# A change to a kernel

A Trainium2 kernel in Tile for eight cores. Each change is traced through the code before it is run; then its result is given, and at the end why.

## The inputs

From the reference program:

~~~python
D_MODEL = 1024
BATCH = 1
SEQ = 1024
DEPTH = 1
D_MIX = D_MODEL
POOL_WINDOWS = (2, 4, 8, 16)
POOL_GROUPS = len(POOL_WINDOWS)
POOL_CH = 64
POOL_WIDTH = POOL_GROUPS * POOL_CH
MAX_WIN = max(POOL_WINDOWS)
HGRN_WIDTH = D_MIX - POOL_WIDTH
HGRN_HEAD_DIM = 128
HGRN_HEADS = HGRN_WIDTH // HGRN_HEAD_DIM
CHUNK = 64
D_FF = 4 * D_MODEL
RMS_EPS = 1e-5
IN_WIDTH = POOL_WIDTH + 4 * HGRN_WIDTH
kernel_name = "hymba_pool_hgrn2_hybrid"
_drawn_inputs = setup_float32
def setup_float32(seed: int = 0) -> dict:
    key = jax.random.key(0)
    ks = jax.random.split(key, 12)
    f32 = jnp.float32
    x = jax.random.normal(ks[0], (BATCH, SEQ, D_MODEL), f32)
    norm_mix_g = 1.0 + 0.05 * jax.random.normal(ks[1], (DEPTH, D_MODEL), f32)
    w_in = jax.random.normal(ks[2], (DEPTH, D_MODEL, IN_WIDTH), f32) * D_MODEL ** -0.5
    pool_w = jax.random.normal(ks[3], (DEPTH, POOL_GROUPS, POOL_CH, POOL_CH), f32) * POOL_CH ** -0.5
    pool_scale = 1.0 + 0.1 * jax.random.normal(ks[4], (DEPTH, POOL_WIDTH), f32)
    hgrn_lb_logits = 0.5 * jax.random.normal(ks[5], (DEPTH, HGRN_WIDTH), f32)
    hgrn_norm_g = 1.0 + 0.05 * jax.random.normal(ks[6], (DEPTH, HGRN_WIDTH), f32)
    w_out = jax.random.normal(ks[7], (DEPTH, D_MIX, D_MODEL), f32) * D_MIX ** -0.5
    norm_mlp_g = 1.0 + 0.05 * jax.random.normal(ks[8], (DEPTH, D_MODEL), f32)
    w_up = jax.random.normal(ks[9], (DEPTH, D_MODEL, D_FF), f32) * D_MODEL ** -0.5
    w_down = jax.random.normal(ks[10], (DEPTH, D_FF, D_MODEL), f32) * D_FF ** -0.5
    final_norm_g = 1.0 + 0.05 * jax.random.normal(ks[11], (D_MODEL,), f32)
    return {"x": x, "norm_mix_g": norm_mix_g, "w_in": w_in, "pool_w": pool_w,
            "pool_scale": pool_scale, "hgrn_lb_logits": hgrn_lb_logits,
            "hgrn_norm_g": hgrn_norm_g, "w_out": w_out, "norm_mlp_g": norm_mlp_g,
            "w_up": w_up, "w_down": w_down, "final_norm_g": final_norm_g}
def setup_float32(seed=0):
    import zlib
    import numpy as np
    out = dict(_drawn_inputs(seed))
    spreads = {}
    factors = {}
    for name, (base, spread) in spreads.items():
        noise = np.random.default_rng([zlib.crc32(name.encode()), seed]).standard_normal(out[name].shape)
        drawn = base * np.exp(spread * noise) if base else spread * noise
        out[name] = __import__('jax').numpy.asarray(drawn.astype(out[name].dtype))
    for name, factor in factors.items():
        out[name] = (out[name] * factor).astype(out[name].dtype)
    return out
def setup_inputs():
    return {k: jnp.asarray(v).astype(jnp.bfloat16) for k, v in setup_float32(0).items()}
~~~

## The kernel

This version passes the check below. Lines that stand in the diff are not repeated here, as marked.

~~~python
import ml_dtypes
import numpy as np
import concourse.bass as bass
from concourse import mybir
from concourse.libnrt import (
    PhysicalAddress,
    get_dma_mask_from_physical,
    logical_to_physical_core_id,
)
BF = mybir.dt.bfloat16
F32 = mybir.dt.float32
ACT = mybir.ActivationFunctionType
OP = mybir.AluOpType
POOL_ENG = mybir.EngineType.Pool
EPS = 1e-5
def input_shard_spec():
    return {
        "x": (None, ("core_a", "core_b"), None),
        "pool_w": (None, "hbm", None, None),
        "pool_scale": (None, "hbm"),
        "hgrn_norm_g": (None, "hbm"),
        "w_up": (None, None, "hbm"),
        "w_down": (None, "hbm", None),
    }
def _level_masks():
    s = np.arange(128)[:, None]
    j = np.arange(64)[None, :]
    cols = []
    for l in range(7):
        m = 1 << l
        cols.append((s // (2 * m) == j // m) & (s % (2 * m) < m))
    return np.concatenate(cols, axis=1).astype(ml_dtypes.bfloat16)
def _core_table():
    t = np.zeros((8, 128, 32), np.float32)
    for r in range(8):
        tg, c = r // 2, r % 2
        for j in range(3):
            live = 1.0 if j < tg else 0.0
            t[r, :, j] = live
            t[r, :, 3 + j] = 1.0 - live
        t[r, :, 6] = 1.0 if tg > 0 else 0.0
        win = np.where(np.arange(128) < 64, (2, 8)[c], (4, 16)[c])
        for k, w in enumerate((2, 4, 8, 16)):
            t[r, :, 7 + k] = win >= w
        t[r, :, 11] = 1.0 / win
# ... lines 46 to 51 stand in the diff
    return PhysicalAddress.from_phys(phys), get_dma_mask_from_physical(arm.pa.phys, phys)
def _bits(mask):
    return bin(mask).count("1")
def _low_bits(mask, n):
    picked = [e for e in range(16) if mask >> e & 1][:n]
    assert len(picked) == n
    return sum(1 << e for e in picked)
def kernel(tc, ins, outs):
    nc = tc.nc
    out = outs[0]
    masks_d = nc.inline_tensor(_level_masks(), name="level_masks")
    ident_d = nc.inline_tensor(np.eye(128).astype(ml_dtypes.bfloat16), name="ident")
    table_d = nc.inline_tensor(_core_table(), name="core_table")
    with (
        tc.sbuf_pool(name="wts", bufs=1) as wp,
# ... lines 67 to 72 stand in the diff
        xt = ap.tile([128, 2, 1024], BF, name="xt")
        xv = ins["x"][0].rearrange("(t p) d -> p t d", p=128)
        for t in range(2):
            nc.sync.dma_start(out=xt[:, t], in_=xv[:, t])
        ident = wp.tile([128, 128], BF, name="ident_sb")
# ... lines 78 to 83 stand in the diff
        wv = ins["w_in"][0].rearrange("(k p) c -> p k c", p=128)
        def load_in(dst, base, width):
            nc.sync.dma_start(
                out=w_in[:, :, dst : dst + width], in_=wv[:, :, bass.ds(c_sp * width + base, width)]
# ... lines 88 to 118 stand in the diff
            out=w_out[:, 1:4],
            in_=ins["w_out"][0, bass.ds(c_sp * 384 + 256, 384), :].rearrange("(k p) n -> p k n", p=128),
# ... lines 121 to 181 stand in the diff
                nc.tensor.matmul(
# ... lines 183 to 213 stand in the diff
            for h in range(3):
                nc.tensor.matmul(
                    ps[:, h], KT[:, h * 2 + c], V[:, c, h * 128 : h * 128 + 128], start=True, stop=True
                )
# ... lines 218 to 236 stand in the diff
                peers = [(tg, *_peer(arm, tg * 2 + me % 2)) for tg in range(4)]
                for tg, pa, mask in sorted(peers, key=lambda q: _bits(q[2])):
                    mine = _low_bits(mask & ~taken, 4)
                    taken |= mine
                    sends.append(
                        bass.RemoteDMATransfer(
                            dma_engine_mask=mine,
                            srcs=[pay[:]],
                            dsts=[bass.Dst(got[:, me // 2], rid=pa.rid, pnc=pa.pnc, write_sem=s_state.sem)],
                            alu_op=bass.HOSTGEN_ALU_COPY,
# ... lines 247 to 288 stand in the diff
                for h in range(3):
                    tok = slice(c * 128, c * 128 + 128)
                    nc.tensor.matmul(ps[:, h], K0[:, h, tok], qr[:, h, tok], start=True, stop=True)
                dg = mp.tile([128, 3, 128], BF, name=f"dg{c}")
                nc.vector.tensor_tensor(
                    dg[:], ps[:], ident[:].unsqueeze(1).broadcast_to([128, 3, 128]), OP.mult
# ... lines 295 to 316 stand in the diff
            cur = uP
# ... lines 318 to 358 stand in the diff
                first = True
                for c in range(2):
                    tok = slice(c * 128, c * 128 + 128)
                    nc.tensor.matmul(
                        ps[:, tok], V[:, c, hs], Dg[c][:, h], start=first, stop=False, skip_group_check=True
                    )
                    first = False
                    for l in range(7):
                        m = 1 << l
                        dst = ps[:, tok].rearrange("p (b two m) -> p b two m", two=2, m=m)[:, :, 1]
                        nc.tensor.matmul(
                            dst, V[:, c, hs], A[h][c][:, l].rearrange("p (b m) -> p b m", m=m),
                            start=False, stop=False, skip_group_check=True,
                        )
# ... lines 373 to 429 stand in the diff
                for k in range(8):
                    nc.tensor.matmul(
                        ps[:], w_up[:, k, f * 128 : f * 128 + 128], h2T[:, k], start=(k == 0), stop=(k == 7)
                    )
# ... lines 434 to 460 stand in the diff
                        cc.wait_inc(semf, 64, acquire=[fin[t][:]])
        late.__exit__(None, None, None)
        ov = out[0].rearrange("(g t p) d -> p g t d", g=4, t=2)
        for t in range(2):
            nc.sync.dma_start(
                out=ov[:, :, t], in_=fin[t][:].rearrange("p g a b -> p g (a b)"), cond=(pid == 0)
            )
~~~

## The check

Each version is built for the chip and then run in the instruction-level simulator with its race detector on. The run must end, and the outputs must be finite and agree with the reference within bounds. A version can fail by a data race, a semaphore race, a deadlock, NaN or inf, wrong values, a read of memory that it has not written, or a refusal by the build. The simulator fills memory that was never written with NaN and refuses most reads of bytes that still belong to an earlier tile. Tile gives a tile its slot at its first write; tiles of one tag take their slots in the order in which the code first writes them, while other ready work may be reordered; a deadlock over slots is found when the kernel is built.

## Change 1, to the kernel above

~~~diff
--- before.py
+++ after.py
@@ -46,6 +46,11 @@
         for i in range(16):
             t[r, :, 16 + i] = 1.0 / (np.minimum(i + 1, win) if tg == 0 else win)
     return t
+def _gate(tc, dma, inst, why):
+    tc.add_manual_dep(
+        dma.ins, inst.ins.name,
+        mybir.DependencyInfo(mybir.DependencyClass.Sync, mybir.DependencyReason.DATA), reason=why,
+    )
 def _peer(arm, rank):
     base = arm.logical - arm.logical % 8
     phys = logical_to_physical_core_id(base + rank, arm.node_id_4, trn_type="TRN2")
@@ -67,6 +72,9 @@
         tc.sbuf_pool(name="act", bufs=1) as ap,
         tc.sbuf_pool(name="rot", bufs=2) as rp,
         tc.psum_pool(name="psum", bufs=8) as pp,
+        tc.manual_schedule(
+            engines={mybir.EngineType.PE, mybir.EngineType.Activation, mybir.EngineType.DVE, POOL_ENG}
+        ),
     ):
         def bank(shape, dt=F32, name="ps"):
             return pp.tile(shape, dt, name=name, tag="ps")
@@ -78,6 +86,7 @@
         nc.scalar.dma_start(out=ident[:], in_=ident_d[:, :])
         gmix = wp.tile([128, 8], BF, name="gmix")
         nc.scalar.dma_start(out=gmix[:], in_=ins["norm_mix_g"].rearrange("o (k p) -> p (o k)", p=128))
+        nc.scalar.preload_act_table_set("sigmoid_and_others")
         pid = nc.sync.partition_id()
         c_sp = nc.sync.snap(pid & 1)
         w_in = wp.tile([128, 8, 1664], BF, name="w_in_sb")
@@ -88,31 +97,34 @@
             )
         F_, V_, Q_, G_, P_ = 0, 384, 768, 1152, 1536
         load_in(F_, 1024, 384)
+        load_in(Q_, 256, 384)
         load_in(P_, 0, 128)
         load_in(V_, 1792, 384)
+        load_in(G_, 2560, 384)
         table = wp.tile([128, 32], F32, name="table")
         pid_pl = nc.gpsimd.partition_id()
         nc.gpsimd.dma_start(out=table[:], in_=table_d[bass.ds(pid_pl, 1), :, :].rearrange("o p f -> p (o f)"))
+        tb = table
         masks = wp.tile([128, 7, 64], BF, name="masks")
         nc.gpsimd.dma_start(out=masks[:], in_=masks_d[:, :].rearrange("p (l j) -> p l j", l=7))
         pscale = wp.tile([128, 1], BF, name="pscale")
         nc.gpsimd.dma_start(out=pscale[:], in_=ins["pool_scale"].rearrange("o p -> p o"))
-        pscale32 = wp.tile([128, 1], F32, name="pscale32")
-        nc.gpsimd.tensor_copy(pscale32[:], pscale[:])
         ghn = wp.tile([128, 3], BF, name="ghn")
         nc.gpsimd.dma_start(out=ghn[:], in_=ins["hgrn_norm_g"].rearrange("o (k p) -> p (o k)", p=128))
         gmlp = wp.tile([128, 8], BF, name="gmlp")
         nc.gpsimd.dma_start(out=gmlp[:], in_=ins["norm_mlp_g"].rearrange("o (k p) -> p (o k)", p=128))
         pw = wp.tile([128, 128], BF, name="pw")
-        nc.gpsimd.memset(pw[:], 0.0)
+        nc.vector.memset(pw[:], 0.0)
         for g in range(2):
             nc.gpsimd.dma_start(out=pw[g * 64 : g * 64 + 64, g * 64 : g * 64 + 64], in_=ins["pool_w"][0, g])
         eps = wp.tile([128, 1], F32, name="eps")
         nc.vector.memset(eps[:], EPS)
+        mhalf = wp.tile([128, 1], F32, name="mhalf")
+        nc.vector.memset(mhalf[:], -0.5)
         ones = wp.tile([128, 128], BF, name="ones")
-        nc.gpsimd.memset(ones[:], 1.0)
-        load_in(Q_, 256, 384)
-        load_in(G_, 2560, 384)
+        nc.vector.memset(ones[:], 1.0)
+        c_dv = nc.vector.snap(nc.vector.partition_id())
+        halo_slot = nc.gpsimd.snap((pid_pl >> 1) + 3 & 3)
         w_out = wp.tile([128, 4, 1024], BF, name="w_out_sb")
         nc.sync.dma_start(out=w_out[:, 0], in_=ins["w_out"][0, bass.ds(c_sp * 128, 128), :])
         nc.sync.dma_start(
@@ -121,61 +133,85 @@
         )
         w_up = wp.tile([128, 8, 2048], BF, name="w_up_sb")
         uv = ins["w_up"][0].rearrange("(k p) c -> p k c", p=128)
-        for h in range(4):
-            nc.sync.dma_start(out=w_up[:, :, h * 512 : h * 512 + 512], in_=uv[:, :, h * 512 : h * 512 + 512])
         dv = ins["w_down"][0].rearrange("(k p) n -> p k n", p=128)
         w_down = [wp.tile([128, 8, 1024], BF, name="w_down_lo"), None]
-        def load_down(half):
-            for h in range(2):
-                k = half * 8 + h * 4
-                nc.sync.dma_start(out=w_down[half][:, h * 4 : h * 4 + 4], in_=dv[:, k : k + 4])
-        load_down(0)
         gfin = wp.tile([128, 1024], BF, name="gfin")
-        nc.sync.dma_start(out=gfin[:], in_=ins["final_norm_g"][:].unsqueeze(0).broadcast_to([128, 1024]))
-        def rms_rows(src, junk):
-            ss = rp.tile([128, 1], F32, name="ss")
-            nc.scalar.activation(junk if isinstance(junk, bass.AP) else junk[:], src, ACT.Square, accum_out=ss[:])
+        def load_up(h, after):
+            hs = slice(h * 512, h * 512 + 512)
+            _gate(tc, nc.sync.dma_start(out=w_up[:, :, hs], in_=uv[:, :, hs]), after, "exchange first")
+        def load_down(half, h, after):
+            k = half * 8 + h * 4
+            dma = nc.sync.dma_start(out=w_down[half][:, h * 4 : h * 4 + 4], in_=dv[:, k : k + 4])
+            _gate(tc, dma, after, "exchange first")
+        def sum_sq(src, junk, on_act, ss):
+            if on_act:
+                nc.scalar.activation(junk, src, ACT.Square, scale=1.0 / 32, accum_out=ss)
+            else:
+                nc.vector.scalar_tensor_tensor(junk, src, 1.0 / 1024, src, OP.mult, OP.mult, accum_out=ss)
+        def rstd(ss, more=None):
             rs = rp.tile([128, 1], F32, name="rs")
-            nc.scalar.activation(rs[:], ss[:], ACT.Sqrt, scale=1.0 / 1024, bias=eps[:])
-            nc.vector.reciprocal(rs[:], rs[:])
+            if more is None:
+                nc.gpsimd.tensor_scalar(rs[:], ss, EPS, None, OP.add)
+            else:
+                nc.gpsimd.scalar_tensor_tensor(rs[:], ss, EPS, more, OP.add, OP.add)
+            nc.gpsimd.tensor_tensor(rs[:], rs[:], mhalf[:], OP.pow)
             return rs
-        def norm_transpose(src, t, gain, dstT):
-            hn = rp.tile([128, 1024], BF, name="hn")
-            rs = rms_rows(src, hn)
-            nc.vector.tensor_scalar(hn[:], src, rs[:], None, OP.mult)
+        def transpose_in(hn, t, gain, dstT):
             ps = bank([128, 8, 128], BF)
             for k in range(8):
                 nc.tensor.transpose(ps[:, k], hn[:, k * 128 : k * 128 + 128], ident[:])
             cols = slice(t * 128, t * 128 + 128)
+            nd = 5
             nc.vector.tensor_tensor(
-                dstT[:, :, cols], ps[:], gain[:].unsqueeze(2).broadcast_to([128, 8, 128]), OP.mult
-            )
+                dstT[:, :nd, cols], ps[:, :nd], gain[:, :nd].unsqueeze(2).broadcast_to([128, nd, 128]), OP.mult
+            )
+            for k in range(nd, 8):
+                nc.scalar.activation(dstT[:, k, cols], ps[:, k], ACT.Copy, scale=gain[:, k : k + 1])
         mix = tc.sbuf_pool(name="mix", bufs=1)
         mp = mix.__enter__()
+        gmix32 = wp.tile([128, 8], F32, name="gmix32")
+        gmlp32 = wp.tile([128, 8], F32, name="gmlp32")
+        pscale32 = wp.tile([128, 1], F32, name="pscale32")
         hT = mp.tile([128, 8, 256], BF, name="hT")
-        for t in range(2):
-            norm_transpose(xt[:, t], t, gmix, hT)
-        def proj_T(off, n=1):
-            ps = bank([128, n, 256])
-            for i in range(n):
-                for k in range(8):
-                    nc.tensor.matmul(
-                        ps[:, i], w_in[:, k, off + i * 128 : off + i * 128 + 128], hT[:, k],
-                        start=(k == 0), stop=(k == 7),
-                    )
+        hns, rss = [], []
+        for t in range(2):
+            hn = rp.tile([128, 1024], BF, name="hn")
+            ss = rp.tile([128, 1], F32, name="ss")
+            sum_sq(xt[:, t], hn[:], t == 0, ss[:])
+            hns.append(hn)
+            rss.append(rstd(ss[:]))
+        nc.scalar.copy(gmix32[:], gmix[:])
+        for t in range(2):
+            nc.vector.tensor_scalar(hns[t][:], xt[:, t], rss[t][:], None, OP.mult)
+        for t in range(2):
+            transpose_in(hns[t], t, gmix32, hT)
+        nc.gpsimd.tensor_copy(pscale32[:], pscale[:])
+        nc.gpsimd.tensor_copy(gmlp32[:], gmlp[:])
+        def proj_T(off):
+            ps = bank([128, 256])
+            for k in range(8):
+                nc.tensor.matmul(
+                    ps[:], w_in[:, k, off : off + 128], hT[:, k], start=(k == 0), stop=(k == 7)
+                )
             return ps
         T0 = mp.tile([128, 3, 256], F32, name="T0")
         K0 = mp.tile([128, 3, 256], BF, name="K0")
         for h in range(3):
             ps = proj_T(F_ + h * 128)
-            nc.scalar.activation(T0[:, h], ps[:, 0], ACT.Sigmoid)
-            nc.scalar.activation(K0[:, h], ps[:, 0], ACT.Sigmoid, scale=-1.0)
+            nc.scalar.activation(T0[:, h], ps[:], ACT.Sigmoid)
+            nc.scalar.activation(K0[:, h], ps[:], ACT.Sigmoid, scale=-1.0)
+        qr = mp.tile([128, 3, 256], BF, name="qr")
+        Q0 = mp.tile([128, 3, 256], BF, name="Q0")
+        for h in range(3):
+            ps = proj_T(Q_ + h * 128)
+            sg = rp.tile([128, 256], BF, name="sg")
+            nc.scalar.activation(sg[:], ps[:], ACT.Sigmoid)
+            nc.vector.tensor_tensor(qr[:, h], ps[:], sg[:], OP.mult)
         pay = ap.tile([128, 404], BF, name="pay")
         uP = mp.tile([128, 16 + 256], BF, name="uP")
-        ps = proj_T(P_)
-        nc.scalar.copy(uP[:, 16:272], ps[:, 0])
-        nc.gpsimd.tensor_copy(pay[:, 388:404], uP[:, 256:272])
+        psP = proj_T(P_)
         V = mp.tile([128, 2, 384], BF, name="V")
+        psV = []
         for t in range(2):
             ps = bank([128, 384])
             for k in range(8):
@@ -183,31 +219,46 @@
                     ps[:], hT[:, k, t * 128 : t * 128 + 128], w_in[:, k, V_ : V_ + 384],
                     start=(k == 0), stop=(k == 7),
                 )
-            nc.scalar.copy(V[:, t], ps[:])
-        Ts, Ks = [T0], [K0]
+            psV.append(ps)
+        def blocks(x, m):
+            return x[:].rearrange("p h t -> p (h t)").rearrange("p (b two m) -> p b two m", two=2, m=m)
+        Ts, Ks, Qs = [T0], [K0], [Q0]
         for l in range(7):
-            m, nb = 1 << l, 768 >> (l + 1)
-            Tl = Ts[l][:].rearrange("p h t -> p (h t)").rearrange("p (b two) -> p b two", two=2)
-            src = Ks[l][:].rearrange("p h t -> p (h t)").rearrange("p (b two m) -> p b two m", two=2, m=m)
-            Kn = mp.tile([128, 3, 256], BF, name=f"K{l + 1}")
-            dst = Kn[:].rearrange("p h t -> p (h t)").rearrange("p (b two m) -> p b two m", two=2, m=m)
-            nc.vector.tensor_tensor(
-                dst[:, :, 0], src[:, :, 0], Tl[:, :, 1:2].broadcast_to([128, nb, m]), OP.mult
-            )
-            nc.scalar.copy(dst[:, :, 1], src[:, :, 1])
+            Tl = blocks(Ts[l], 1)
             Tn = mp.tile([128, 3, 256 >> (l + 1)], F32, name=f"T{l + 1}")
-            nc.vector.tensor_tensor(
-                Tn[:].rearrange("p h t -> p (h t)"), Tl[:, :, 0], Tl[:, :, 1], OP.mult
-            )
-            Ks.append(Kn)
+            nc.gpsimd.tensor_tensor(
+                Tn[:].rearrange("p h t -> p (h t)"), Tl[:, :, 0, 0], Tl[:, :, 1, 0], OP.mult
+            )
             Ts.append(Tn)
         T7 = Ts[7]
+        def climb(X, l, side, name):
+            m, nb = 1 << l, 768 >> (l + 1)
+            src, Tl = blocks(X[l], m), blocks(Ts[l], 1)
+            Xn = mp.tile([128, 3, 256], BF, name=f"{name}{l + 1}")
+            dst = blocks(Xn, m)
+            nc.scalar.copy(dst[:, :, 1 - side], src[:, :, 1 - side])
+            nc.vector.tensor_tensor(
+                dst[:, :, side], src[:, :, side], Tl[:, :, 1 - side].broadcast_to([128, nb, m]), OP.mult
+            )
+            X.append(Xn)
+        for l in range(7):
+            climb(Ks, l, 0, "K")
+            if l == 2:
+                nc.scalar.copy(uP[:, 16:272], psP[:])
+            if l == 3:
+                nc.vector.tensor_tensor(Q0[:], qr[:], T0[:], OP.mult)
+        for t in range(2):
+            nc.scalar.copy(V[:, t], psV[t][:])
+        nc.gpsimd.tensor_copy(pay[:, 388:404], uP[:, 256:272])
+        nc.gpsimd.tensor_tensor(pay[:, 384:387], T7[:, :, 0], T7[:, :, 1], OP.mult)
+        nc.gpsimd.memset(pay[:, 387:388], 0.0)
         ps = bank([128, 6, 128], BF)
         for h in range(3):
             for c in range(2):
                 nc.tensor.transpose(ps[:, h * 2 + c], Ks[7][:, h, c * 128 : c * 128 + 128], ident[:])
         KT = mp.tile([128, 6, 128], BF, name="KT")
         nc.scalar.copy(KT[:], ps[:])
+        climb(Qs, 0, 1, "Q")
         U = []
         for c in range(2):
             ps = bank([128, 3, 128])
@@ -218,19 +269,18 @@
             U.append(ps)
         U0 = mp.tile([128, 3, 128], BF, name="U0")
         nc.scalar.copy(U0[:], U[0][:])
+        climb(Qs, 1, 1, "Q")
         for h in range(3):
             nc.vector.scalar_tensor_tensor(
                 pay[:, h * 128 : h * 128 + 128], U0[:, h], T7[:, h, 1:2], U[1][:, h], OP.mult, OP.add
             )
-        nc.vector.tensor_tensor(pay[:, 384:387], T7[:, :, 0], T7[:, :, 1], OP.mult)
-        nc.gpsimd.memset(pay[:, 387:388], 0.0)
         got = ap.tile([128, 4, 404], BF, name="got")
         oth = [ap.tile([128, 1024], BF, name=f"oth{t}") for t in range(2)]
         dth = [ap.tile([128, 1024], BF, name=f"dth{t}") for t in range(2)]
         fin = [ap.tile([128, 4, 2, 512], BF, name=f"fin{t}") for t in range(2)]
         shared = [got[:], *(b[:] for b in oth), *(b[:] for b in dth), *(b[:] for b in fin)]
-        with tc.collective(replica_groups=[list(range(8))], shared_outs=shared, sems=7) as cc:
-            s_state, s_o0, s_o1, s_d0, s_d1, s_f0, s_f1 = cc.sems
+        with tc.collective(replica_groups=[list(range(8))], shared_outs=shared, sems=8) as cc:
+            s_state, s_o0, s_o1, s_d0, s_d1, s_d2, s_f0, s_f1 = cc.sems
             for arm in tc.SwitchCoreId([POOL_ENG], n=512):
                 me = arm.logical % 8
                 taken, sends = 0, []
@@ -247,42 +297,36 @@
                         )
                     )
                 cc.remote_dma_fused(sends)
+            sent = nc.gpsimd.memset(rp.tile([1, 1], F32, name="sent")[:], 0.0)
+            for h in range(4):
+                load_up(h, sent)
+            for h in range(2):
+                load_down(0, h, sent)
             cc.wait_inc(s_state, 16, acquire=[got[:]])
-            qr = mp.tile([128, 3, 256], BF, name="qr")
-            Q0 = mp.tile([128, 3, 256], BF, name="Q0")
-            for h in range(3):
-                ps = proj_T(Q_ + h * 128)
-                sg = rp.tile([128, 256], BF, name="sg")
-                nc.scalar.activation(sg[:], ps[:, 0], ACT.Sigmoid)
-                nc.vector.tensor_tensor(qr[:, h], ps[:, 0], sg[:], OP.mult)
-            nc.vector.tensor_tensor(Q0[:], qr[:], T0[:], OP.mult)
+            A = [[None, None] for _ in range(3)]
+            sc = [[bank([128, 7, 64]) for c in range(2)] for h in range(3)]
+            def scores(l):
+                m = 1 << l
+                for h in range(3):
+                    for c in range(2):
+                        tok = slice(c * 128, c * 128 + 128)
+                        rhs = Qs[l][:, h, tok].rearrange("p (b two m) -> p b two m", two=2, m=m)[:, :, 1]
+                        nc.tensor.matmul(
+                            sc[h][c][:, l].rearrange("p (b m) -> p b m", m=m), Ks[l][:, h, tok], rhs,
+                            start=True, stop=True,
+                        )
+            scores(0)
+            scores(1)
+            for l in range(2, 7):
+                climb(Qs, l, 1, "Q")
+                scores(l)
+            Q8 = mp.tile([128, 3, 128], BF, name="Q8")
             G1 = mp.tile([128, 3, 256], BF, name="G1")
             for h in range(3):
-                ps = proj_T(G_ + h * 128)
-                sg = rp.tile([128, 256], BF, name="sg")
-                nc.scalar.activation(sg[:], ps[:, 0], ACT.Sigmoid)
-                nc.vector.scalar_tensor_tensor(
-                    G1[:, h], ps[:, 0], ghn[:, h : h + 1], sg[:], OP.mult, OP.mult
-                )
-            Qs = [Q0]
-            for l in range(7):
-                m, nb = 1 << l, 768 >> (l + 1)
-                Tl = Ts[l][:].rearrange("p h t -> p (h t)").rearrange("p (b two) -> p b two", two=2)
-                src = Qs[l][:].rearrange("p h t -> p (h t)").rearrange("p (b two m) -> p b two m", two=2, m=m)
-                Qn = mp.tile([128, 3, 256], BF, name=f"Q{l + 1}")
-                dst = Qn[:].rearrange("p h t -> p (h t)").rearrange("p (b two m) -> p b two m", two=2, m=m)
-                nc.vector.tensor_tensor(
-                    dst[:, :, 1], src[:, :, 1], Tl[:, :, 0:1].broadcast_to([128, nb, m]), OP.mult
-                )
-                nc.scalar.copy(dst[:, :, 0], src[:, :, 0])
-                Qs.append(Qn)
-            Q8 = mp.tile([128, 3, 256], BF, name="Q8")
-            nc.scalar.copy(Q8[:, :, 0:128], Qs[7][:, :, 0:128])
-            for h in range(3):
-                nc.vector.tensor_scalar(
-                    Q8[:, h, 128:256], Qs[7][:, h, 128:256], T7[:, h, 0:1], None, OP.mult
-                )
-            A = [[None, None] for _ in range(3)]
+                for c in range(2):
+                    a = mp.tile([128, 7, 64], BF, name=f"A{h}{c}")
+                    nc.vector.tensor_tensor(a[:], sc[h][c][:], masks[:], OP.mult)
+                    A[h][c] = a
             Dg = []
             for c in range(2):
                 ps = bank([128, 3, 128])
@@ -295,22 +339,37 @@
                 )
                 Dg.append(dg)
             for h in range(3):
-                for c in range(2):
-                    ps = bank([128, 7, 64])
-                    tok = slice(c * 128, c * 128 + 128)
-                    for l in range(7):
-                        m = 1 << l
-                        rhs = Qs[l][:, h, tok].rearrange("p (b two m) -> p b two m", two=2, m=m)[:, :, 1]
-                        nc.tensor.matmul(
-                            ps[:, l].rearrange("p (b m) -> p b m", m=m), Ks[l][:, h, tok], rhs,
-                            start=True, stop=True,
-                        )
-                    a = mp.tile([128, 7, 64], BF, name=f"A{h}{c}")
-                    nc.vector.tensor_tensor(a[:], ps[:], masks[:], OP.mult)
-                    A[h][c] = a
-            tb = table
-            halo_slot = nc.vector.snap((nc.vector.partition_id() >> 1) + 3 & 3)
-            nc.vector.tensor_scalar(
+                ps = proj_T(G_ + h * 128)
+                sg = rp.tile([128, 256], BF, name="sg")
+                nc.scalar.activation(sg[:], ps[:], ACT.Sigmoid)
+                nc.vector.scalar_tensor_tensor(
+                    G1[:, h], ps[:], ghn[:, h : h + 1], sg[:], OP.mult, OP.mult
+                )
+            nc.scalar.preload_act_table_set("natural_log_exp_and_others")
+            nc.gpsimd.tensor_tensor(
+                Q8[:], Qs[7][:, :, 128:256], T7[:, :, 0:1].broadcast_to([128, 3, 128]), OP.mult
+            )
+            wj = mp.tile([128, 3, 3], F32, name="wj")
+            dp = mp.tile([128, 3, 3], F32, name="dp")
+            for j in (1, 2):
+                nc.gpsimd.tensor_scalar(
+                    dp[:, j], got[:, j, 384:387], tb[:, j : j + 1], tb[:, 3 + j : 4 + j], OP.mult, OP.add
+                )
+            nc.gpsimd.tensor_tensor(dp[:, 0], dp[:, 1], dp[:, 2], OP.mult)
+            nc.gpsimd.tensor_scalar(wj[:, 0], dp[:, 0], tb[:, 0:1], None, OP.mult)
+            nc.gpsimd.tensor_scalar(wj[:, 1], dp[:, 2], tb[:, 1:2], None, OP.mult)
+            nc.gpsimd.tensor_copy(wj[:, 2], tb[:, 2:3].broadcast_to([128, 3]))
+            S = mp.tile([128, 3, 384], F32, name="S")
+            Sb = mp.tile([128, 3, 128], BF, name="Sb")
+            for j in range(3):
+                nc.gpsimd.tensor_tensor(
+                    S[:, j].rearrange("p (h v) -> p h v", h=3),
+                    got[:, j, 0:384].rearrange("p (h v) -> p h v", h=3),
+                    wj[:, j].unsqueeze(2).broadcast_to([128, 3, 128]), OP.mult,
+                )
+            nc.gpsimd.tensor_tensor(S[:, 0], S[:, 0], S[:, 1], OP.add)
+            nc.gpsimd.tensor_tensor(Sb[:].rearrange("p h v -> p (h v)"), S[:, 0], S[:, 2], OP.add)
+            nc.gpsimd.tensor_scalar(
                 uP[:, 0:16], got[:, bass.ds(halo_slot, 1), 388:404].rearrange("p o f -> p (o f)"),
                 tb[:, 6:7], None, OP.mult,
             )
@@ -318,41 +377,19 @@
             for k, w in enumerate((1, 2, 4, 8)):
                 nxt = mp.tile([128, 272], F32, name=f"win{k}", tag="win", bufs=2)
                 lo = 2 * w - 1
-                nc.vector.scalar_tensor_tensor(
+                nc.gpsimd.scalar_tensor_tensor(
                     nxt[:, lo:272], cur[:, lo - w : 272 - w], tb[:, 7 + k : 8 + k], cur[:, lo:272], OP.mult, OP.add
                 )
                 cur = nxt
             pT = mp.tile([128, 256], BF, name="pT")
             edge = mp.tile([128, 16], F32, name="edge")
-            nc.vector.tensor_tensor(edge[:], cur[:, 16:32], tb[:, 16:32], OP.mult)
-            nc.vector.tensor_tensor(pT[:, 0:16], edge[:], uP[:, 16:32], OP.subtract)
-            nc.vector.scalar_tensor_tensor(
+            nc.gpsimd.tensor_tensor(edge[:], cur[:, 16:32], tb[:, 16:32], OP.mult)
+            nc.gpsimd.tensor_tensor(pT[:, 0:16], edge[:], uP[:, 16:32], OP.subtract)
+            nc.gpsimd.scalar_tensor_tensor(
                 pT[:, 16:256], cur[:, 32:272], tb[:, 11:12], uP[:, 32:272], OP.mult, OP.subtract
             )
             yT = ap.tile([128, 4, 256], BF, name="yT")
-            ps = bank([128, 256])
-            nc.tensor.matmul(ps[:], pw[:], pT[:], start=True, stop=True)
-            nc.scalar.activation(yT[:, 0], ps[:], ACT.Copy, scale=pscale32[:])
-            wj = mp.tile([128, 3, 3], F32, name="wj")
-            dp = mp.tile([128, 3, 3], F32, name="dp")
-            for j in (1, 2):
-                nc.vector.tensor_scalar(
-                    dp[:, j], got[:, j, 384:387], tb[:, j : j + 1], tb[:, 3 + j : 4 + j], OP.mult, OP.add
-                )
-            nc.vector.tensor_tensor(dp[:, 0], dp[:, 1], dp[:, 2], OP.mult)
-            nc.vector.tensor_scalar(wj[:, 0], dp[:, 0], tb[:, 0:1], None, OP.mult)
-            nc.vector.tensor_scalar(wj[:, 1], dp[:, 2], tb[:, 1:2], None, OP.mult)
-            S = mp.tile([128, 3, 128], F32, name="S")
-            Sb = mp.tile([128, 3, 128], BF, name="Sb")
-            for h in range(3):
-                hs = slice(h * 128, h * 128 + 128)
-                nc.vector.tensor_scalar(S[:, h], got[:, 0, hs], wj[:, 0, h : h + 1], None, OP.mult)
-                nc.vector.scalar_tensor_tensor(
-                    S[:, h], got[:, 1, hs], wj[:, 1, h : h + 1], S[:, h], OP.mult, OP.add
-                )
-                nc.vector.scalar_tensor_tensor(
-                    Sb[:, h], got[:, 2, hs], tb[:, 2:3], S[:, h], OP.mult, OP.add
-                )
+            po = []
             for h in range(3):
                 ps = bank([128, 256])
                 hs = slice(h * 128, h * 128 + 128)
@@ -373,57 +410,66 @@
                 nc.tensor.matmul(
                     ps[:, 128:256], U0[:, h], Qs[7][:, h, 128:256], start=False, stop=False, skip_group_check=True
                 )
-                nc.tensor.matmul(ps[:], Sb[:, h], Q8[:, h], start=False, stop=True, skip_group_check=True)
+                po.append(ps)
+            for h in range(3):
+                ps = po[h]
+                nc.tensor.matmul(
+                    ps[:, 0:128], Sb[:, h], Qs[7][:, h, 0:128], start=False, stop=False, skip_group_check=True
+                )
+                nc.tensor.matmul(ps[:, 128:256], Sb[:, h], Q8[:, h], start=False, stop=True, skip_group_check=True)
                 sq = rp.tile([128, 256], BF, name="sq")
                 nc.scalar.activation(sq[:], ps[:], ACT.Square)
                 pn = bank([128, 256])
                 nc.tensor.matmul(pn[:], ones[:], sq[:], start=True, stop=True)
                 rs = rp.tile([128, 256], F32, name="rso")
-                nc.scalar.activation(rs[:], pn[:], ACT.Sqrt, scale=1.0 / 128, bias=eps[:])
-                nc.vector.reciprocal(rs[:], rs[:])
+                nc.scalar.activation(rs[:], pn[:], ACT.Ln, scale=1.0 / 128, bias=eps[:])
+                nc.scalar.activation(rs[:], rs[:], ACT.Exp, scale=-0.5)
                 gr = rp.tile([128, 256], F32, name="gr")
                 nc.vector.tensor_tensor(gr[:], rs[:], G1[:, h], OP.mult)
                 nc.vector.tensor_tensor(yT[:, 1 + h], ps[:], gr[:], OP.mult)
+            ps = bank([128, 256])
+            nc.tensor.matmul(ps[:], pw[:], pT[:], start=True, stop=True)
+            nc.scalar.activation(yT[:, 0], ps[:], ACT.Copy, scale=pscale32[:])
             def pair_send(src, dst, sem):
                 for arm in tc.SwitchCoreId([POOL_ENG], n=512):
                     pa, mask = _peer(arm, (arm.logical % 8) ^ 1)
                     assert mask == 0xFFFF
-                    cc.remote_dma(
-                        dst[:], src[:], remote_sem=sem, pid=pa.pnc, routing_id=pa.rid, dma_engine_mask=mask
-                    )
-                cc.wait_inc(sem, 16, acquire=[dst[:]])
-            def pair_sum(psums, base, sem, dst, name):
-                part = lp.tile([128, 1024], BF, name=f"part_{name}")
-                res = base if base.dtype == F32 else ap.tile([128, 1024], F32, name=f"res_{name}")
-                for n in range(2):
-                    ns = slice(n * 512, n * 512 + 512)
-                    nc.scalar.copy(part[:, ns], psums[n][:])
-                pair_send(part, dst, sem)
-                for n in range(2):
-                    ns = slice(n * 512, n * 512 + 512)
-                    nc.vector.tensor_tensor(res[:, ns], psums[n][:], base[:, ns], OP.add)
-                nc.vector.tensor_tensor(res[:], res[:], dst[:], OP.add)
-                return res
+                    cc.remote_dma(dst, src, remote_sem=sem, pid=pa.pnc, routing_id=pa.rid, dma_engine_mask=mask)
             mix.__exit__(None, None, None)
             late = tc.sbuf_pool(name="late", bufs=1, reuse_waits="tile")
             lp = late.__enter__()
             w_down[1] = lp.tile([128, 8, 1024], BF, name="w_down_hi")
-            load_down(1)
             h2T = lp.tile([128, 8, 256], BF, name="h2T")
-            x1 = []
+            x1 = [ap.tile([128, 1024], F32, name=f"x1_{t}") for t in range(2)]
+            halves = (slice(0, 512), slice(512, 1024))
+            ops = []
             for t, sem in ((0, s_o0), (1, s_o1)):
-                psums = []
+                part = lp.tile([128, 1024], BF, name=f"part_o{t}")
+                pss = [bank([128, 512]) for n in range(2)]
                 for n in range(2):
-                    ps = bank([128, 512])
-                    for k in range(4):
+                    for k in (1, 2, 3, 0):
                         nc.tensor.matmul(
-                            ps[:], yT[:, k, t * 128 : t * 128 + 128], w_out[:, k, n * 512 : n * 512 + 512],
-                            start=(k == 0), stop=(k == 3),
+                            pss[n][:], yT[:, k, t * 128 : t * 128 + 128], w_out[:, k, halves[n]],
+                            start=(k == 1), stop=(k == 0),
                         )
-                    psums.append(ps)
-                x1.append(pair_sum(psums, xt[:, t], sem, oth[t], f"o{t}"))
-            for t in range(2):
-                norm_transpose(x1[t][:], t, gmlp, h2T)
+                    (nc.scalar.copy if n else nc.vector.tensor_copy)(part[:, halves[n]], pss[n][:])
+                pair_send(part[:], oth[t][:], sem)
+                for n in range(2):
+                    nc.vector.tensor_tensor(x1[t][:, halves[n]], pss[n][:], xt[:, t, halves[n]], OP.add)
+            sent = nc.gpsimd.memset(rp.tile([1, 1], F32, name="sent")[:], 0.0)
+            for h in range(2):
+                load_down(1, h, sent)
+            nc.sync.dma_start(out=gfin[:], in_=ins["final_norm_g"][:].unsqueeze(0).broadcast_to([128, 1024]))
+            for t, sem in ((0, s_o0), (1, s_o1)):
+                cc.wait_inc(sem, 16, acquire=[oth[t][:]])
+                hn = rp.tile([128, 1024], BF, name="hn")
+                s2 = rp.tile([128, 2], F32, name="s2")
+                for n in range(2):
+                    nc.vector.tensor_tensor(x1[t][:, halves[n]], x1[t][:, halves[n]], oth[t][:, halves[n]], OP.add)
+                    sum_sq(x1[t][:, halves[n]], hn[:, halves[n]], True, s2[:, n : n + 1])
+                rs = rstd(s2[:, 0:1], s2[:, 1:2])
+                nc.vector.tensor_scalar(hn[:], x1[t][:], rs[:], None, OP.mult)
+                transpose_in(hn, t, gmlp32, h2T)
             aT = lp.tile([128, 16, 256], BF, name="aT")
             for f in range(16):
                 ps = bank([128, 256])
@@ -434,27 +480,49 @@
                 r = rp.tile([128, 256], F32, name="r", bufs=4)
                 nc.scalar.activation(r[:], ps[:], ACT.Relu)
                 nc.vector.tensor_tensor(aT[:, f], r[:], r[:], OP.mult)
-            for t, sem, semf in ((0, s_d0, s_f0), (1, s_d1, s_f1)):
-                psums = []
+            c_own = nc.vector.snap((c_dv & 1) * 512)
+            sems = ((s_d0, None, s_f0), (s_d1, s_d2, s_f1))
+            for t in range(2):
+                sa, sb, semf = sems[t]
+                part = lp.tile([128, 1024], BF, name=f"part_d{t}")
+                pss = [bank([128, 512]) for n in range(2)]
                 for n in range(2):
-                    ps = bank([128, 512])
                     for k in range(16):
                         nc.tensor.matmul(
-                            ps[:], aT[:, k, t * 128 : t * 128 + 128], w_down[k // 8][:, k % 8, n * 512 : n * 512 + 512],
+                            pss[n][:], aT[:, k, t * 128 : t * 128 + 128], w_down[k // 8][:, k % 8, halves[n]],
                             start=(k == 0), stop=(k == 15),
                         )
-                    psums.append(ps)
-                x2 = pair_sum(psums, x1[t], sem, dth[t], f"d{t}")
+                    if n == 0 or t == 0:
+                        nc.scalar.copy(part[:, halves[n]], pss[n][:])
+                    else:
+                        nc.scalar.copy(part[:, 512:768], pss[n][:, 0:256])
+                        nc.vector.tensor_copy(part[:, 768:1024], pss[n][:, 256:512])
+                    if sb is not None:
+                        pair_send(part[:, halves[n]], dth[t][:, halves[n]], (sa, sb)[n])
+                    elif n == 1:
+                        pair_send(part[:], dth[t][:], sa)
+                    nc.vector.tensor_tensor(x1[t][:, halves[n]], pss[n][:], x1[t][:, halves[n]], OP.add)
+                s2 = rp.tile([128, 2], F32, name="s2")
                 y = lp.tile([128, 2, 512], BF, name=f"y{t}")
-                rs = rms_rows(x2[:], y[:].rearrange("p a b -> p (a b)"))
-                nc.vector.scalar_tensor_tensor(
-                    y[:].rearrange("p a b -> p (a b)"), x2[:], rs[:], gfin[:], OP.mult, OP.mult
-                )
+                yo = lp.tile([128, 512], BF, name=f"yo{t}")
+                x2g = lp.tile([128, 512], F32, name=f"x2g{t}")
+                if sb is None:
+                    cc.wait_inc(sa, 16, acquire=[dth[t][:]])
+                for n in range(2):
+                    if sb is not None:
+                        cc.wait_inc((sa, sb)[n], 16, acquire=[dth[t][:, halves[n]]])
+                    nc.vector.tensor_tensor(x1[t][:, halves[n]], x1[t][:, halves[n]], dth[t][:, halves[n]], OP.add)
+                    sum_sq(x1[t][:, halves[n]], y[:, n], True, s2[:, n : n + 1])
+                nc.vector.tensor_tensor(
+                    x2g[:], x1[t][:, bass.ds(c_own, 512)], gfin[:, bass.ds(c_own, 512)], OP.mult
+                )
+                rs = rstd(s2[:, 0:1], s2[:, 1:2])
+                nc.vector.tensor_scalar(yo[:], x2g[:], rs[:], None, OP.mult)
                 for arm in tc.SwitchCoreId([POOL_ENG], n=512):
                     me = arm.logical % 8
                     pa, mask = _peer(arm, 0)
                     cc.remote_dma(
-                        fin[t][:, me // 2, me % 2], y[:, me % 2], remote_sem=semf,
+                        fin[t][:, me // 2, me % 2], yo[:], remote_sem=semf,
                         pid=pa.pnc, routing_id=pa.rid, dma_engine_mask=_low_bits(mask, 8),
                     )
                     if me == 0:
~~~

### Trace

1. Hunks in order.
   - `_gate` adds manual Sync edges. Four engines go under `manual_schedule`.
   - Loads of Q and G move up, small memsets move to DVE, and `mhalf` is new. `c_dv` lives on DVE and `halo_slot` on Pool.
   - Weight loads go behind a `sent` memset. The norm is split into `sum_sq`, `rstd` (Pool pow) and `transpose_in` (DVE 5 slices, ACT 3).
   - Q projection moves before the exchange. The T chain goes to Pool, and `climb` serves K and Q. `sems=8`.
   - Scores use six banks held together. State mixing and pooling move to Pool. `Q8` is halved, and Sqrt becomes Ln/Exp.
   - Pair sends split from their waits. `s_d2` is new, and `yo` holds only the core's own half.

2. Norm. With ACT, `scale=1.0 / 32` before Square gives x²/1024. With DVE, `src * 1/1024 * src` gives the same, so `ss` is already the mean. `rstd` adds EPS once, or `(ss+EPS)+more` for two halves, then raises to `mhalf` = -0.5. Every `accum_out` target is F32. `mhalf` is written by `nc.vector.memset(mhalf[:], -0.5)` before use. The junk in `hn` is rewritten whole by `tensor_scalar`. `hn` has two slots and `hns` keeps two. All Pool operands are SBUF; the Trainium skill does not say whether Pool takes pow, so this remains a small doubt.

3. `transpose_in`: do two engines reading one bank collide? `ps` is 8·128·2 = 2048 bytes, one bank; DVE reads slices 0–4, ACT 5–7. Same-bank pairs within one tensor are ordered by Tile's bank tracking. `gmix32` is written by `nc.scalar.copy` earlier on ACT, and `gmlp32` and `pscale32` by Pool copies of loaded tiles.

4. PSUM slots under fixed order. First writes are: two transposes, F×3, Q×3, P, V×2, so 11. The ninth (Q h=2... F, Q and transposes make 8, so the ninth is P) needs the first transpose bank, whose readers come earlier on DVE and ACT. V0 and V1 need the second transpose bank and F0, both freed by early reads. KT then needs F1, also freed.
   - `psP` is freed by the ACT copy at l==2, `psV` after the K climb. None of these waits on KT, U or later PE work.

5. Scores: sc takes six banks, written first in `scores(0)`. Alive before that are at most KT, U[0], U[1], whose readers (`KT` copy, `U0` copy, the `pay` ops) precede in code. Nothing else on PE needs a bank until all seven levels are in, then six DVE mask products free them. Dg fits in the two spare banks anyway. Each level writes columns l·64 to l·64+63 with `start=True`; clearing bits leaves data, and no level accumulates later. No slot cycle.

6. Level indices. `climb(Ks,0,0)`: m=1, nb=384, the even half times the odd T0, odd copied. l=3: m=8, nb=48. l=6: m=64, nb=6, with T6 flattened to 12 values. K matches the removed formula. For Q, side=1 multiplies the odd half by the even T. Q1 and Q2 exist before `scores(0)` and `scores(1)`; the loop at l=2 makes Q3 and scores Q2; at l=6 makes Q7 and scores Q6. `Q0` is written at l==3 of the K loop, before `climb(Qs,0,...)`.

7. Pool state. dp0 = dp1·dp2; wj0 = dp0·live0, wj1 = dp2·live1, wj2 = live2 copied to three columns. S0+S1+S2 equals the removed chain. `Q8` [128,3,128] is Q7's second half times T7[:, :, 0:1]; the first half uses Qs[7] directly, as the removed copy did. `got` is read after `wait_inc(s_state, 16, ...)` on Pool itself, four senders of four engines. Halo slot ((pid>>1)+3)&3 is unchanged. The window at k=2 reuses win0's slot after k=1 has read it; k=3 reads from column 7, which win2 starts at.

8. Accumulation in `po`. The first matmul has `start=first`, clearing the whole bank; columns 128:256 overwrite first, then add. The split Sb matmuls both have `start=False`. Is the lower half read without a stop? The Trainium skill states last_mm has no observable effect, and `skip_group_check=True` is set. Three `po` banks plus rotating `pn` fit eight.

9. Ln with scale 1/128 and bias `eps`, then Exp at -0.5, equals the reciprocal root. The Trainium skill puts exp and ln in one set, the one preloaded.

10. Exchange. Pool: send o0, send o1, memset `sent`, wait s_o0, rstd, wait s_o1. Both sends precede any wait, so paired cores cannot block each other. Down, t=0: s_d0 gets 16. t=1: s_d1 and s_d2 get 16 each, one per half, each with its own acquire. No semaphore is shared by two sends of one peer. `fin` still sends 8 engines from each of 8 cores, matching 64. Core 0's t=0 final wait comes after its s_d0 send, so core 1 is not held.

11. Gates: DMA waits on a Pool memset that itself has no late input. `w_down_hi` overlays mix tiles, whose readers, the pool matmul on `pT` included, all precede `mix.__exit__`. No loop appears.

12. Own half. `c_own` = (c_dv & 1)·512, so 0 or 512, plus 512 ≤ 1024. `x2g` is read after both halves added `dth`. `yo` matches `fin[t][:, me // 2, me % 2]`, 512 wide. At t=1, n=1, ACT copies 0:256 and DVE 256:512 of one bank; Tile orders them, and their part ranges tile 512:1024.

13. Space in bytes: weights about 88,096; act 42,976; rot 14,592; mix 58,208. Sum 203,872 against about 212,992, a 9 KiB margin. Late is 47,104, under mix.

14. Weighing: no step reaches a fault. The riskiest new access is six score banks held under fixed PE order, closed by `A[h][c] = a` products that precede any further bank need in excess of eight. Doubts left are Pool's pow and the builder's view of `stop`. The forecast is a pass.

Verdict before the run: it passes the check (chance of passing: 80 in 100).

### Result

The version was refused by the build.

~~~text
ValueError: I-1053: Engine Pool is invalid for TensorScalarPtr instruction. Must be DVE. A scalar_tensor_tensor runs only on the Vector engine (DVE), and the compiler refuses the program. Use nc.vector.scalar_tensor_tensor
~~~

## Trying a fix

The message says that a `scalar_tensor_tensor`, built as a TensorScalarPtr instruction, was issued on Pool, while only DVE runs it. It names no line. Three printed calls have that form: the `more` branch of `rstd`, the four window steps that write `nxt`, and the write of `pT[:, 16:256]`. Change 1 turned the last two from `nc.vector` to `nc.gpsimd` and added the first. Trace steps 2 and 7 followed their arithmetic and memory, and step 2 doubted only pow, not this form. The repair puts each call on DVE with the same operands. Their neighbours, the halo write by `tensor_scalar`, `edge` and the pow, are other instructions and can stay on Pool. Splitting each call into two Pool instructions would also drop the form, but costs extra instructions and, in the windows, an extra tile.

~~~diff
--- before.py
+++ after.py
@@ -154,5 +154,5 @@
                 nc.gpsimd.tensor_scalar(rs[:], ss, EPS, None, OP.add)
             else:
-                nc.gpsimd.scalar_tensor_tensor(rs[:], ss, EPS, more, OP.add, OP.add)
+                nc.vector.scalar_tensor_tensor(rs[:], ss, EPS, more, OP.add, OP.add)
             nc.gpsimd.tensor_tensor(rs[:], rs[:], mhalf[:], OP.pow)
             return rs
@@ -378,5 +378,5 @@
                 nxt = mp.tile([128, 272], F32, name=f"win{k}", tag="win", bufs=2)
                 lo = 2 * w - 1
-                nc.gpsimd.scalar_tensor_tensor(
+                nc.vector.scalar_tensor_tensor(
                     nxt[:, lo:272], cur[:, lo - w : 272 - w], tb[:, 7 + k : 8 + k], cur[:, lo:272], OP.mult, OP.add
                 )
@@ -386,5 +386,5 @@
             nc.gpsimd.tensor_tensor(edge[:], cur[:, 16:32], tb[:, 16:32], OP.mult)
             nc.gpsimd.tensor_tensor(pT[:, 0:16], edge[:], uP[:, 16:32], OP.subtract)
-            nc.gpsimd.scalar_tensor_tensor(
+            nc.vector.scalar_tensor_tensor(
                 pT[:, 16:256], cur[:, 32:272], tb[:, 11:12], uP[:, 32:272], OP.mult, OP.subtract
             )
~~~

No printed Pool call of this form remains. The DVE window steps wait for the Pool write of `uP[:, 0:16]`, which needs only `got`, `tb` and earlier work, so the fixed orders of the two engines close no cycle. Tiles and semaphores keep their counts, and the two `win` slots are reused after their reads. The remaining risk is what the refusal may have hidden: Pool's `tensor_tensor` with pow, its `tensor_scalar` with pointer scalars, or a fault at run time. A pass is more likely than not. Chance of passing: 70 in 100.

The patched version passed the check.

The run confirms the cause and that Pool's pow and pointer-scalar `tensor_scalar` pass this check; the patched version was not run on a chip. The patch cures the fault and gives up Pool execution of the three places. No hunk was run alone. "In the windows, an extra tile" is false: the product can go to `nxt` and `cur` be added in place.

## Why change 1 failed

The case turns on the rule in the message: this operation runs only on the Vector engine. Before the change, the window and `pT` operations stood on `nc.vector`, and `rms_rows` had no two-part sum.

Which place raised the refusal is likely the first window instruction, because the earlier `rstd(ss[:])` calls leave `more` at None and take the legal branch. A repair at that place alone would have left the `pT` fill and the `more` branch with the same fault.

On a chip. The build refuses this version, so no program exists and nothing reaches a chip.

The trace in hindsight. Step 2 went wrong. It wrote "All Pool operands are SBUF" and asked only about pow, so memory was checked but not whether Pool has the instruction. It described `(ss+EPS)+more` without noting which call on Pool computes it. Step 7 traced the window's columns and slots but passed over the engine change that the diff prints. The doubt about pow was misplaced: the patched version keeps it on Pool. Step 14's "no step reaches a fault" is false for the same reason, and the six score banks it calls riskiest are the same in the patched version.

Steps 7 and 10 also treat `cc.wait_inc` as a wait that Pool executes. By default it only declares a coming count, and later accesses to the acquired buffers wait. Thus nothing stands still at those lines, and "Both sends precede any wait" names waits that Pool does not execute. Paired cores do not block because neither `part` depends on `oth`, and the Pool work in `rstd` that does depend on it stands after both sends. The remark in step 10 on core 0's final wait rests on the same misreading. In step 4 the fragment "Q h=2..." is confused, though the ninth bank is P as stated. The byte sums of step 13 recount correctly.

To carry over. When a change moves an operation to another engine, check that the engine offers that very instruction, apart from operand memory and arithmetic; by this message `scalar_tensor_tensor` exists only on the Vector engine, while Pool's `tensor_scalar` and `tensor_tensor` were accepted in the patched version.
